# A change to a kernel

A Trainium2 kernel in raw Bass. Each change is traced through the code before it is run; then its result is given, and at the end why.

## The inputs

From the reference program:

~~~python
D_MODEL = 1024
BATCH = 1
SEQ = 256
DEPTH = 2
CTX_LEN = 256
GRID_W = 64
N_HEADS = 16
HEAD_DIM = D_MODEL // N_HEADS
D_FF = 2816
N_MIXERS = 2
NA_KH_MAX = 8
NA_KW = 16
NA_QC = 16
NA_KBW = 2 * NA_KW
CONV_W = 3
ROPE_BASE = 10000.0
N_MOD = 9
N_NA_LAYERS = (DEPTH + N_MIXERS - 1) // N_MIXERS
N_CONV_LAYERS = DEPTH // N_MIXERS
DN_ALPHA = (2.0 * DEPTH) ** 0.25
DN_BETA = (8.0 * DEPTH) ** -0.25
LN_EPS = 1e-6
N_META = 16
CHUNK = 128
PAD = CHUNK
ROPE_THETA = 10000.0
EPS = 1e-6
LB_FLOOR = 1e-30
RET_HEADS = 4
RET_DK = 128
RET_DV = 256
HG_HEADS = 8
HG_DK = 128
HG_DV = 128
DA_HEADS = 8
DA_DH = 64
DA_DV = 2 * DA_DH
N_BRANCH = 3
BRANCH_WIDTH = 1024
Q_BLOCK = 128
MASK_VALUE = -1e30
RET_QK_W = RET_HEADS * RET_DK
RET_V_W = RET_HEADS * RET_DV
HG_K_W = HG_HEADS * HG_DK
HG_V_W = HG_HEADS * HG_DV
DA_QK_W = DA_HEADS * 2 * DA_DH
DA_V_W = DA_HEADS * DA_DV
IN_WIDTH = sum(IN_SPLITS)
F32 = jnp.float32
_drawn_inputs = setup_inputs
def setup_inputs(seed=0):
    out = dict(first_inputs(seed))
    for name, value in second_inputs(seed + 1).items():
        if name != "x":
            out[name + "_2"] = value
    return out
def setup_inputs(seed=0):
    import zlib
    import numpy as np
    out = dict(_drawn_inputs(seed))
    spreads = {}
    factors = {'na_rpb': 26.951,
     'hg_lb_2': 13.119,
     'da_subln_g_2': 4.827,
     'norm_ffn_g_2': 2.842,
     'ffn_conv_b_2': 5.51,
     'norm_final_g_2': 8.114}
    for name, (base, spread) in spreads.items():
        noise = np.random.default_rng([zlib.crc32(name.encode()), seed]).standard_normal(out[name].shape)
        drawn = base * np.exp(spread * noise) if base else spread * noise
        out[name] = jnp.asarray(drawn.astype(out[name].dtype))
    for name, factor in factors.items():
        out[name] = (out[name] * factor).astype(out[name].dtype)
    return out
~~~

## The kernel

This version passes the check below. Parts that the changes do not touch are left out, as marked.

~~~python
from contextlib import ExitStack
import math
import numpy as np
import concourse.bass as bass
from concourse import mybir
F32 = mybir.dt.float32
F32R = mybir.dt.float32r
I32 = mybir.dt.int32
ALU = mybir.AluOpType
ACT = mybir.ActivationFunctionType
AX = mybir.AxisListType
P = 128
D = 1024
KT = D // P
F = 2816
FT = F // P
SEQ = 256
CTX = 256
N_META = 16
T1 = SEQ + CTX
T2 = N_META + SEQ
DEPTH = 2
PW = 512
UW = 256
NSLOT = 4
SHALLOW = ((0, 4), (4, 4))
DEEP = ((0, 4), (4, 4), (8, 4), (12, 4), (16, 3), (19, 3))
# ... lines 28 to 34 stand in the diff
HH = 8
DH = 8
ALPHA = (2.0 * DEPTH) ** 0.25
EPS = 1e-6
IN_W = 13312
TURN = 4
CHUNKS = ((0, 128), (128, 128), (256, 16))
LEVELS = (1, 2, 4, 8, 16, 32, 64)
NEG = -1e30
COLS = {}
_at = 0
for _name, _n in (("c", 2 * KT), ("ada_b", DEPTH * 9 * KT), ("ln_g", DEPTH * 3 * KT), ("ln_b", DEPTH * 3 * KT),
                  ("mix_g", DEPTH * KT), ("ffn_g", DEPTH * KT), ("final_g", KT), ("sc_w", 3 * KT),
                  ("conv_w", DEPTH * 3 * 2 * FT), ("conv_b", DEPTH * 2 * FT), ("hg_lb", DEPTH * KT),
                  ("subln", DEPTH), ("lam", DEPTH * 4)):
    COLS[_name] = _at
    _at += _n
NCOL = _at
C1 = {"ident": 0, "rot": 128, "cos": 256, "sin": 512, "colmask": 768, "fold": 832}
# ... lines 54 to 84 left out
def second_constants():
# ... lines 86 to 99 left out
    reset = np.ones(T2, np.float32)
    reset[[t0 for t0, _ in CHUNKS]] = 0.0
# ... lines 102 to 110 left out
def gemm_steps(w):
    steps = []
    def add(name, units, src, layer=0, t0=0, T=SEQ, kch=SHALLOW, unroll=False):
# ... lines 114 to 127 left out
    for layer in range(DEPTH):
# ... lines 129 to 149 left out
    for layer in range(DEPTH):
        w_in = w["w_in_2"][layer]
        for n, kinds in enumerate(((("store", 4, 0, 0), ("store", 4, 1024, 8), ("gate", 4, 2048, 16)),
# ... lines 153 to 164 left out
            add("mgate", 4, plain(w_in, 10240 + n * D), layer, T=T2)
            steps[-1]["n"] = n
            steps[-1]["begun"] = 2
            add("branch", 4, plain(w["w_branch_2"][layer, n]), layer, T=T2)
# ... lines 169 to 176 left out
    for s in steps:
        s["U0"], s["S0"] = U, S
# ... lines 179 to 181 left out
def part_hosts():
    return [S0 + x * n // parts for S0, n, parts in ADA_HOSTS for x in range(parts)]
HOST = part_hosts()
def ada_parts(S):
    return [A for A in range(ADA_PARTS) if HOST[A] == S] if isinstance(S, int) else ()
def turn_host(t):
    return HOST[4 * TURN * t - 1]
RPB_W = 128
def two_block_kernel(nc, w, tokens, meta, cols_d, const1_d, const2_d, rpb_d, rpb_skew, out_d):
    steps, n_chunks = gemm_steps(w)
    ctx = ExitStack()
    with ctx:
        def sem(name):
            return ctx.enter_context(nc.semaphore(name))
# ... lines 196 to 206 left out
        R = Region(base)
# ... lines 208 to 215 left out
        ones = R.take("ones", [P, P])
# ... lines 217 to 219 left out
        RS = R.take("RS", [P, 2, T1])
# ... lines 221 to 258 left out
        NT = Region(A4.at - 4 * (NH * 6 * GRID_W + CTX) - 4 * KT * T1)
        SB = NT.take("SB", [P, 4, T1])
        PT = NT.take("PT", [P, 4, T1])
# ... lines 262 to 268 left out
        B = Region(common_end)
        H = B.take("H", [P, KT, T2])
# ... lines 271 to 281 left out
        EX = B.take("EX", [P, KT, T2])
        MI = B.take("MI", [P, 24, T2])
        MJ = B.take("MJ", [P, 8, T2])
        MG = B.take("MG", [P, 8, T2])
        assert B.at <= arena - 4 * NC2 - 96
        QB = Region(oh_at).take("QB", [P, KT, T2])
# ... lines 288 to 299 left out
        TN = Region(b_inner).take("TN", [P, KT, T2])
        PS = ctx.enter_context(nc.psum_tensor("PS", [P, 8, PW], F32))
# ... lines 302 to 313 left out
        s_free = sem("units_evacuated")
# ... lines 315 to 331 left out
        s_rdev = sem("rdev_ready")
# ... lines 333 to 337 left out
        ACTS = {"glu": 1, "cgate": 1, "gate": 1, "forget": 2, "mgate": 1, "conv": 3}
# ... lines 339 to 351 left out
        def ahead(s, i, p):
            nch = len(s["kch"])
            for c in range(nch):
                S = s["S0"] + 2 * nch * i + nch * p + c + NSLOT
# ... lines 356 to 382 left out
        def unit_of(S):
            s = next(s for s in reversed(steps) if s["S0"] <= S)
            return s["U0"] + (S - s["S0"]) // len(s["kch"])
# ... lines 386 to 388 left out
        for A in range(ADA_PARTS):
            before = previous(A)
            due = HOST[before] + 4 if before is not None else {PSG: 47, PRS: 47, TAIL: 71}.get(part_slot[A], 1)
            issue.append(max([due] + issue[-1:]))
        assert all(at <= HOST[A] + 4 for A, at in enumerate(issue))
# ... lines 394 to 396 left out
        def col(name, n=0, w=1):
            return cols[:, bass.ds(COLS[name] + n, w)]
        def flat(ap):
            return ap.rearrange("p a t -> p (a t)")
        def bc(ap, n):
            return bass.AP(ap.tensor, ap.offset, [ap.ap[0], [0, n], *ap.ap[1:]])
        def sm(name, c=0):
            names = ("ag", "ag_", "gate", "gate_", "xg", "xb", "ab", "ab_", "lbm0", "lbm1", "olb0", "olb1",
                     "sub", "lam", "t0", "t1", "t2", "t3")
            at = names.index(name + "_" * c) * KT
            return small[:, at:at + KT]
        def smcol(name, n, c=0, w=1):
            names = ("ag", "ag_", "gate", "gate_", "xg", "xb", "ab", "ab_", "lbm0", "lbm1", "olb0", "olb1",
                     "sub", "lam", "t0", "t1", "t2", "t3")
            return small[:, bass.ds(names.index(name + "_" * c) * KT + n, w)]
        turns_done, pairs_done = [0], [0]
        SUM_BANK, VAR_BANK, COL_BANK, ROW_BANK = 4, 5, 5, 6
        def bank(p, j, n=1):
            return PS[:, 2 * p + j:2 * p + j + n, :]
        def ones_pair(b, src, T, v):
# ... lines 417 to 422 stand in the diff
            for k in range(n):
                last = nc.tensor.matmul(dst, ones[:], src[:, k, :], start=(k == 0), stop=(k == n - 1))
            return last
        def merge_room(n, u):
            if n == 0:
                return MG[:, 2 * u:2 * u + 2, :]
            if n == 2:
                return GR[:, 2 * u:2 * u + 2, :]
            return GR1[:, 2 * u:2 * u + 2, :] if u < 3 else GR2[:, :, :]
        def early_bank(n, u):
            return ((4, 6), (6, 6), (0, 2))[n][u]
        def gate_room(s, n):
            if s["name"] == "gate" and s["tile"] == 16:
                return MI[:, bass.ds(16 + n, 2), :]
            return MG[:, bass.ds(n, 2), :]
        s_nvt = sem("na_values_transposed")
        s_nvc = sem("na_values_copied")
        s_nrot = sem("na_rotated")
        s_nrc = sem("na_rope_cosine_parts")
        s_nr1 = sem("na_sin_part")
        s_nr2 = sem("na_roped")
        s_ns = sem("na_scores")
        s_nm = sem("na_biased_and_max")
        s_ne = sem("na_exp")
        s_nr = sem("na_sum_inverse")
        s_nw = sem("na_even_probs")
# ... lines 449 to 454 stand in the diff
        s_vt = sem("values_transposed")
        s_vc = sem("values_copied")
        s_rot = sem("rotated")
        s_rope1 = sem("sin_part")
        s_rope2 = sem("roped")
        s_dec = sem("decay_ready")
        s_ropec = sem("rope_cosine_parts")
        s_rs = sem("ret_scores")
        s_rd = sem("ret_scores_decayed")
        s_lamp = sem("lambda_products")
        s_lams = sem("lambda_sums")
        s_lame = sem("lambda_exps")
        s_ds = sem("da_scores")
        s_dx = sem("da_masked_and_max")
        s_de = sem("da_exp")
        s_dw = sem("da_weights")
        s_dt = sem("da_weights_transposed")
        s_dp = sem("da_values_summed")
# ... lines 473 to 499 left out
        s_rrd = sem("rms_rdev")
        s_modd_final = sem("rms_scaled_final")
        s_rmod = sem("rms_scaled")
# ... lines 503 to 505 left out
        ident = con1[:, 0:P]
# ... lines 507 to 524 left out
        def pair_rdev(n, v):
            if n == 0:
                return bc(MJ[:, v, :], 2)
# ... lines 528 to 542 left out
        def tail_high(act, layer, n, v):
            act.wait_ge(s_ot, pair_first(layer, n) + v + 1)
            nc.scalar.copy(OH[:, 2 * v:2 * v + 2, :], EX[:, 2 * v:2 * v + 2, :]).then_inc(s_oth, 1)
# ... lines 546 to 558 left out
        def values_pe(pe, s, n):
# ... lines 560 to 565 left out
            for f in range(KT):
                last = nc.tensor.transpose(PS[0:wd, 4 + f // 4, (f % 4) * P:(f % 4 + 1) * P],
                                           src[:, f, t0:t0 + wd], ident)
            last.then_inc(s_vt, 1)
        def values_act(act, s, n):
            t0, wd = CHUNKS[n]
            act.wait_ge(s_vt, 3 * (3 * s["layer"] + s["values"]) + n + 1)
            nc.scalar.copy(VT[0:wd, n, :].rearrange("p (a t) -> p a t", a=2), PS[0:wd, 4:6, :]).then_inc(s_vc, 1)
# ... lines 574 to 602 left out
        def ret_pe(pe, layer, U_end, early):
            pe.wait_ge(s_free, U_end + 2)
# ... lines 605 to 693 left out
        def lambda_pe(pe, layer):
            pe.wait_ge(s_lamp, layer + 1)
            nc.tensor.matmul(PS[:, 6, 0:2], ones[:], sm("t0")[:, 0:2], start=True, stop=True).then_inc(s_lams, 1)
# ... lines 697 to 703 left out
        def lambda_dve(dve, link, layer):
# ... lines 705 to 708 left out
            link(nc.vector.tensor_scalar(sm("sub")[:, 0:1], col("subln", layer), 1.0 - lambda_init, None, ALU.mult))
        def da_pe(pe, s, U_end, early):
            layer = s["layer"]
            pe.wait_ge(s_free, U_end + 2)
            u0, hh0 = DU * layer, tail_first(layer, 2)
            rope_pe(pe, s, (14, 15), U_end + 2)
# ... lines 715 to 765 left out
        def da_act(act, layer, early_split, early_gate):
            u0, hh0 = DU * layer, tail_first(layer, 2)
            for t in range(DU + 8):
                if 5 <= t < DU + 5:
# ... lines 770 to 781 left out
                    last = nc.scalar.copy(wt[:, 0:full * P].rearrange("p (c t) -> p c t", c=full)[:, :, 0:wd],
                                          PS[:, 4, 0:full * P].rearrange("p (c t) -> p c t", c=full)[:, :, 0:wd])
                    if n == 2:
                        last = nc.scalar.copy(wt[0:N_META, 2 * P:2 * P + wd], PS[0:N_META, 4, 2 * P:2 * P + wd])
# ... lines 786 to 796 left out
                if t >= 7 and (t - 7) % 3 == 2:
                    h = (t - 7) // 3
                    act.wait_ge(s_o, hh0 + h + 1)
                    nc.scalar.copy(EX[:, h, :], PS[:, 5 + h % 2, 0:T2])
# ... lines 801 to 810 left out
                if t >= 8 and (t - 8) % 3 == 2:
                    h = (t - 8) // 3
                    act.wait_ge(s_oms, hh0 + h + 1)
                    nc.scalar.copy(MI[:, 16 + h, :], PS[:, 7, 0:T2]).then_inc(s_osum, 1)
# ... lines 815 to 871 left out
        Q_, CBT, K_ = MI[:, 0:8, :], MI[:, 8:16, :], MI[:, 16:24, :]
# ... lines 873 to 918 left out
        def hg_pe(pe, layer, U_end, early):
            pe.wait_ge(s_free, U_end + 2)
# ... lines 921 to 935 left out
            for n in range(2):
                for h in range(HH):
                    last = nc.tensor.transpose(PS[:, 2 * n + h // 4, (h % 4) * P:(h % 4 + 1) * P],
                                               K_[:, h, n * P:(n + 1) * P], ident)
# ... lines 940 to 950 left out
            def outs(v):
                if v == 3:
                    pe.wait_ge(s_free, U_end + 4)
# ... lines 954 to 963 left out
            def square_sums(v):
                pe.wait_ge(s_osq, u0 + v + 1)
                for x in range(2):
                    last = nc.tensor.matmul(PS[:, hg_out_bank(v) + x, 0:T2], ones[:], QB[:, 2 * v + x, :],
# ... lines 968 to 994 left out
        def hg_act(act, layer, early_split, early_gate):
# ... lines 996 to 1004 left out
            for n in range(2):
                act.wait_ge(s_ht, t + LEVEL_PE + n + 1)
                nc.scalar.copy(KDT[:, n, :].rearrange("p (a t) -> p a t", a=2),
# ... lines 1008 to 1023 left out
        def hg_pool_first(pool, layer, U_end):
            pool.wait_ge(s_free, U_end + 2)
            nc.gpsimd.memset(AM[:], 0.0).then_inc(s_hp, 1)
            left_exponents(pool, layer, 0)
        def left_exponents(pool, layer, n):
# ... lines 1029 to 1034 left out
            left, _, _ = halves((EX, MJ)[n % 2][:], LEVELS[n])
            cl, _, ref = halves(CBT, LEVELS[n])
# ... lines 1037 to 1075 left out
        def right_exponents(dve, layer, n):
# ... lines 1077 to 1082 left out
            _, er, _ = halves((EX, MJ)[n % 2][:], LEVELS[n])
            _, cr, ref = halves(CBT, LEVELS[n])
            nc.vector.tensor_tensor(er, cr, ref, ALU.subtract).then_inc(s_hr, 1)
        def level_operands(dve, layer, n):
            s = LEVELS[n]
            el, er, _ = halves((EX, MJ)[n % 2][:], s)
            kl, _, _ = halves(K_, s)
            _, qr, _ = halves(Q_, s)
            bl, br, _ = halves((QB, QB1)[n % 2][:], s)
# ... lines 1092 to 1096 left out
        def hg_dve(dve, link, layer, early_split, early_gate):
            t, d, a, p = HT * layer, HDV * layer, HAC * layer, HPO * layer
            def pick_scores():
# ... lines 1100 to 1102 left out
                for c, (t0, wd) in enumerate(CHUNKS):
                    mask = con2[0:wd, m:m + wd].bitcast(I32)
                    if c < 2:
                        for g in range(2):
                            last = nc.vector.copy_predicated(AM[:, 4 * g:4 * g + 4, t0:t0 + wd], bc(mask, 4),
                                                             PS[:, 2 * c + g, :].rearrange("p (h t) -> p h t", h=4))
                    else:
                        last = nc.vector.copy_predicated(AM[0:wd, :, t0:t0 + wd], bc(mask, HH),
                                                         PS[0:wd, 4, 0:HH * wd].rearrange("p (h t) -> p h t", h=HH))
                last.then_inc(s_hk, 1)
            def pick_level(n, c):
# ... lines 1114 to 1120 left out
                for t0, wd, src in parts:
                    src = src.rearrange("p a (h t) -> p (a h) t", t=wd)
                    mask = con2[0:wd, m:m + wd].bitcast(I32)
                    last = nc.vector.copy_predicated(right_half(AM[0:wd, :, t0:t0 + wd], s),
                                                     bc(right_half(mask, s), HH), right_half(src, s))
# ... lines 1126 to 1180 left out
        NU = 4 * KT
# ... lines 1182 to 1194 left out
        def na_values_pe(pe, h):
# ... lines 1196 to 1200 left out
            for f in range(4):
                last = nc.tensor.transpose(PS[:, SUM_BANK, f * P:(f + 1) * P], NVT[:, 4 * a + f, n * P:(n + 1) * P],
                                           ident)
            last.then_inc(s_nvt, 1)
        def na_values_act(act, h):
            n, a = divmod(h, 2)
            act.wait_ge(s_nvt, h + 1)
            nc.scalar.copy(NV[:, n, a * PW:(a + 1) * PW], PS[:, SUM_BANK, :]).then_inc(s_nvc, 1)
        def na_rope_dve(dve, i):
            sin = bc(con1[:, C1["sin"]:C1["sin"] + SEQ], 2)
            x, rot = na_tiles(i), RS[:, i % 2, :].rearrange("p (a t) -> p a t", a=2)
            dve.wait_ge(s_nrot, i + 1)
            nc.vector.tensor_tensor(rot, PS[:, COL_BANK, :].rearrange("p (a t) -> p a t", a=2), sin,
                                    ALU.mult).then_inc(s_nr1, 1)
            dve.wait_ge(s_nr1, i + 1)
            dve.wait_ge(s_nrc, i + 1)
            nc.vector.tensor_tensor(x, x, rot, ALU.add).then_inc(s_nr2, 1)
        def na_bias_dve(dve, heads):
            dve.wait_ge(s_bias, 16 * 12)
            tb = TB[:, heads, :, :].rearrange("p h j c -> p (h j) c")
            colmask = con1[:, C1["colmask"]:C1["colmask"] + GRID_W]
            nc.vector.tensor_tensor(tb, tb, bc(colmask, 6 * (heads.stop - heads.start)), ALU.add)
        def na_pe(pe, U_end):
            pe.wait_ge(s_free, U_end + 2)
            pe.wait_ge(s_mod, ADA // TURN)
# ... lines 1226 to 1231 stand in the diff
                    if j >= 2:
                        pe.wait_ge(s_nm, 2 * j - 2)
                    for hl in range(2):
# ... lines 1235 to 1244 stand in the diff
                        for hl in range(2):
                            last = nc.tensor.matmul(PS[64 * hl:64 * hl + 64, 6 + hp % 2, qt * P:(qt + 1) * P],
                                                    NV[:, c, (2 * hp + hl) * HD:(2 * hp + hl + 1) * HD],
# ... lines 1248 to 1262 stand in the diff
            return SB[:, u % 6, :] if u % 6 < 4 else SB2[:, u % 6 - 4, :]
        def na_act(act):
            act.wait_ge(s_lb, 1)
            e = small[:, 15 * KT:17 * KT]
            nc.scalar.activation(e, e, ACT.Exp).then_inc(s_lbe, 1)
# ... lines 1268 to 1277 stand in the diff
                    nc.scalar.activation(sb(u), sb(u), ACT.Exp, bias=nst[:, u % 6, 0:1], scale=-1.0,
                                         accum_out=nst[:, u % 6, 1:2]).then_inc(s_ne, 1)
                if t >= 11 and (t - 11) % 4 == 3:
                    hp = (t - 11) // 4
                    act.wait_ge(s_no, 2 * hp + 2)
                    nc.scalar.copy(XH[:, hp, 0:SEQ], PS[:, 6 + hp % 2, 0:SEQ]).then_inc(s_no_high, 1)
        def na_dve(dve, link):
            a0, a1 = col("hg_lb", 0, KT), col("hg_lb", KT, KT)
            link(nc.vector.tensor_tensor(sm("t0"), a0, a1, ALU.max))
            link(nc.vector.tensor_tensor(sm("t1"), a0, sm("t0"), ALU.subtract))
            nc.vector.tensor_tensor(sm("t2"), a1, sm("t0"), ALU.subtract).then_inc(s_lb, 1)
            nc.vector.memset(TBZ[:, NH * 6 * GRID_W:], 0.0)
            na_rope_dve(dve, 7)
            for t in range(NU + 12):
                if 2 <= t < NU + 2:
                    u = t - 2
                    dve.wait_ge(s_ne, u + 1)
                    nc.vector.reciprocal(nst[:, u % 6, 2:3], nst[:, u % 6, 1:2]).then_inc(s_nr, 1)
                    if u % 2:
                        dve.wait_ge(s_nr, u + 1)
                        nc.vector.tensor_scalar(sb(u), sb(u), nst[:, u % 6, 2:3], None, ALU.mult).then_inc(s_nwd, 1)
                if t < NU:
                    hd, qt = 2 * (t // 4) + t % 2, t // 2 % 2
                    dve.wait_ge(s_ns, t + 1)
                    if t >= 6:
                        dve.wait_ge(s_nt, t - 5)
                    at = (6 * hd + 2 - 2 * qt) * GRID_W
                    b = TBZ[:, at:at + SEQ]
                    b = bass.AP(b.tensor, b.offset, [b.ap[0], [NH * 6 * GRID_W - at, 2], [1, SEQ]])
                    bk = score_bank(t)
# ... lines 1308 to 1314 stand in the diff
        def na_low(dve, hp):
            dve.wait_ge(s_no_high, hp + 1)
            nc.vector.tensor_tensor(XL[:, hp, 0:SEQ], PS[:, 6 + hp % 2, 0:SEQ], XH[:, hp, 0:SEQ].bitcast(F32),
                                    ALU.subtract).then_inc(s_no_low, 1)
        def na_pool(pool):
            cos = bc(con1[:, C1["cos"]:C1["cos"] + SEQ], 2)
            for i in range(KT):
                pool.wait_ge(s_nrot, i + 1)
                nc.gpsimd.tensor_tensor(na_tiles(i), na_tiles(i), cos, ALU.mult).then_inc(s_nrc, 1)
            for u in range(0, NU, 2):
                pool.wait_ge(s_nr, u + 1)
                nc.gpsimd.tensor_scalar(sb(u), sb(u), nst[:, u % 6, 2:3], None,
                                        ALU.mult).then_inc(s_nw, 1)
        def rms_squares(m):
            return SQ if m and m % 2 == 0 else TN
        def rms_pe_pair(pe, m, v):
            if m and v == 3:
                pe.wait_ge(s_sqacc, 5 * m)
                nc.tensor.matmul(PS[:, VAR_BANK, 0:T2], ones[:], rms_squares(m)[:, 0, :], start=True, stop=False)
            pe.wait_ge(s_rsq, 4 * m + v + 1)
            last = ones_pair(VAR_BANK, rms_squares(m), T2, v)
            if v == 3:
                last.then_inc(s_rsum, 1)
        def rms_act_pair(act, m, v, U_end):
            k = slice(2 * v, 2 * v + 2)
            if m:
                act.wait_ge(s_free, U_end + v - 1)
            nc.scalar.activation(rms_squares(m)[:, k, :], H[:, k, :], ACT.Square).then_inc(s_rsq, 1)
        def rms_act(act, m):
            act.wait_ge(s_rsum, m + 1)
            nc.scalar.activation(RS[:, 0, 0:T2], PS[:, VAR_BANK, 0:T2], ACT.Ln, bias=epsc[:, 0:1],
                                 scale=1.0 / D).then_inc(s_rln, 1)
            act.wait_ge(s_rln, m + 1)
            nc.scalar.activation(RS[:, 1, 0:T2], RS[:, 0, 0:T2], ACT.Exp, scale=-0.5).then_inc(s_rrd, 1)
            if m < 4:
                for k in range(0, KT, 2):
                    act.wait_ge(s_rmod, KT * m + k + 2)
# ... lines 1352 to 1363 stand in the diff
                                            ALU.subtract).then_inc(s_rxl, 1)
        block = ctx.enter_context(nc.Block())
        @block.sync
        def _(sp):
            def ada_src(n, c):
                layer, i = divmod(n, ADA // DEPTH)
                v = w["ada_w"][layer].rearrange("(k p) n -> p k n", p=P)
                return [v[:, 2 * c + x, PW * i:PW * i + PW] for x in range(2)]
            def load(dst, loaded, parts):
                for src, ks, ns in parts:
                    sp.dma_start(dst[:, ks, ns], src).then_inc(loaded, 16)
            def load_ada(dst, loaded, n, c):
                for x, src in enumerate(ada_src(n, c)):
                    d = dst[:, 2 * x:2 * x + 2, :].rearrange("p a n -> p (a n)")
                    sp.dma_start(d, src).then_inc(loaded, 16)
            def load_part(A):
                slot, before = part_slot[A], previous(A)
                if before is not None:
                    sp.wait_ge(s_ada, 4 * ADA_FIRST + before + 1)
                elif slot == PSG:
                    sp.wait_ge(s_hl, FT + 2)
                elif slot == TAIL:
                    sp.wait_ge(s_chunk, steps[2]["S0"] + 4)
# ... lines 1387 to 1389 left out
            def load_unit(s, u, p, S0):
                for c, (k0, nk) in enumerate(s["kch"]):
                    S, slot = S0 + c, slot_of(s, p, c)
# ... lines 1393 to 1400 left out
            for s in steps:
                nch = len(s["kch"])
                if rolled(s):
                    with sp.Fori(0, s["units"] // 2) as i:
                        for p in range(2):
                            load_unit(s, 2 * i + p, p, s["S0"] + nch * (2 * i + p))
                else:
                    for u in range(s["units"]):
                        load_unit(s, u, u % 2, s["S0"] + nch * u)
            sp.wait_ge(s_modd_final, KT)
            sp.dma_start(out_d, TN[:, :, N_META:T2]).then_inc(s_out, 16)
            sp.wait_ge(s_out, 16)
        @block.tensor
        def _(pe):
            for _ in range(4):
                pe.sem_inc(s_chunk, 1)
            norms = rmss = 0
# ... lines 1418 to 1455 left out
            def early_chunk(s, x):
                u, c = divmod(x, 2)
                S, b = s["S0"] + x, early_bank(s["n"], u)
# ... lines 1459 to 1469 left out
            for n_step, s in enumerate(steps):
# ... lines 1471 to 1477 left out
                elif name in ("store", "gate", "forget", "mgate", "conv"):
                    mh, ml = NHh, NHl
                elif name == "branch":
# ... lines 1481 to 1483 left out
                def rows_ready(u, c, k_end):
                    if not rolled(s) and u:
                        return
                    if name in ("glu", "v", "cgate"):
                        pe.wait_ge(s_xl, 2 * norms + c + 1)
                    if name == "branch":
                        pe.wait_ge(s_tail_low, pair_first(s["layer"], s["n"]) + 2 * c + 2)
                    if s.get("after_rms"):
                        pe.wait_ge(s_rxl, 2 * rmss + c - 1)
# ... lines 1493 to 1498 left out
                def gemm_unit(u, p, S, slot0):
                    kch = s["kch"]
                    for c, (k0, nk) in enumerate(kch):
# ... lines 1502 to 1506 left out
                        for j in range(2):
                            out = bank(p, j)[:, :, 0:T].rearrange("p a n -> p (a n)")
# ... lines 1509 to 1523 left out
                def sum_pair(v):
                    pe.wait_ge(s_acc, 5 * (norms + 1))
                    nc.tensor.matmul(PS[:, SUM_BANK, 0:T], ones[:], row_acc(T), start=True, stop=False)
                    pe.wait_ge(s_free, s["U0"] + v + 3)
                    return ones_pair(SUM_BANK, X, T, v)
                U_end, nch = s["U0"] + s["units"], len(s["kch"])
                if rolled(s):
                    with pe.Fori(0, s["units"] // 2) as i:
                        for p in range(2):
                            gemm_unit(2 * i + p, p, s["S0"] + nch * (2 * i + p), slot_of(s, p, 0))
                else:
                    if s.get("norm") and norms == 0:
                        pe.wait_ge(s_ones, 1)
                    for u in range(s.get("begun", 0), s["units"]):
                        gemm_unit(u, u % 2, s["S0"] + nch * u, slot_of(s, u % 2, 0))
                        if s["U0"] + u - 1 in turn_unit:
                            ada_columns(turn_unit.index(s["U0"] + u - 1))
                        if s.get("at") == 9216 and u == 1:
                            lambda_pe(pe, s["layer"])
                        if s.get("at") == 7168 and u == 0:
                            pe.wait_ge(s_lame, s["layer"] + 1)
                        if s.get("values") is not None and u < 3:
                            values_pe(pe, s, u)
                        if u in s.get("rope", ()):
# ... lines 1548 to 1553 stand in the diff
                        pe.wait_ge(s_sq, 4 * norms + v + 1)
# ... lines 1555 to 1567 stand in the diff
                    (ret_pe, hg_pe, da_pe)[s["mixer"]](pe, s if s["mixer"] == 2 else s["layer"], U_end,
                                                       lambda x: early_chunk(steps[n_step + 1], x))
        @block.scalar
        def _(act):
            norms = rmss = 0
            def split_high(S, slot, nk):
                act.wait_ge(s_raw[slot], 8 * (S - slot) + 32)
                act.wait_ge(s_chunk, S + 1)
                nc.scalar.copy(high[:, slot, 0:nk, :], raw[:, slot, 0:nk, :]).then_inc(s_high, 1)
            def split_x_high(m):
                for k in range(0, KT, 2):
                    act.wait_ge(s_modd, KT * m + k + 2)
                    T = T1 if m < 2 else SEQ
                    nc.scalar.copy(XH[:, k:k + 2, 0:T], TQ[:, k:k + 2, 0:T]).then_inc(s_xh, 1)
            def residual_rows(m, T):
                for k in range(KT):
                    dst = X[:, k, 0:T] if m < 5 else H[:, k, N_META:T2]
                    nc.scalar.activation(dst, TC[:, k, 0:T], ACT.Identity, bias=sm("xb")[:, k:k + 1],
# ... lines 1586 to 1595 left out
            def early_high(x, s):
                split_high(s["S0"] + NSLOT + x, x, 4)
            def early_sigmoid(u, s):
                b = early_bank(s["n"], u)
                act.wait_ge(s_chunk, s["S0"] + 2 * u + 6)
                nc.scalar.activation(merge_room(s["n"], u), PS[:, b:b + 2, 0:T2], ACT.Sigmoid).then_inc(s_act, 1)
            for n_step, s in enumerate(steps):
                name, T = s["name"], s["T"]
                def epilogue(u, p):
                    U = s["U0"] + u
                    done = s["S0"] + len(s["kch"]) * (u + 1) + 4
                    if name == "glu":
                        act.wait_ge(s_hl, s["hid0"] + u + 1)
                        act.wait_ge(s_chunk, done)
                        nc.scalar.activation(SG[:, p:p + 1, 0:T], bank(p, 0)[:, :, 0:T],
                                             ACT.Sigmoid).then_inc(s_act, 1)
                    elif name == "cgate":
                        act.wait_ge(s_chunk, done)
                        act.wait_ge(s_free, U + 1)
                        nc.scalar.copy(SG[:, p:p + 1, 0:T], bank(p, 0)[:, :, 0:T]).then_inc(s_act, 1)
                    elif name in ("gate", "mgate"):
                        act.wait_ge(s_chunk, done)
                        room = merge_room(s["n"], u) if name == "mgate" else gate_room(s, 2 * u)
                        nc.scalar.activation(room, bank(p, 0, 2)[:, :, 0:T],
                                             ACT.Sigmoid).then_inc(s_act, 1)
                    elif name == "forget":
                        act.wait_ge(s_chunk, done)
                        ps = bank(p, 0, 2)[:, :, 0:T]
# ... lines 1624 to 1626 left out
                    elif name == "conv":
# ... lines 1628 to 1630 left out
                        for j in range(2):
                            ft = FT * j + u
                            nc.scalar.activation(CB[:, 2 * p + j:2 * p + j + 1, :], bank(p, j)[:, :, 0:T], ACT.Identity,
                                                 bias=col("conv_b", s["layer"] * 2 * FT + ft),
                                                 scale=col("conv_w", (3 * s["layer"] + 2) * 2 * FT + ft)
                                                 ).then_inc(s_act, 1)
                def conv_high(u, p):
                    act.wait_ge(s_gb, s["gb0"] + u + 1)
                    nc.scalar.copy(G2H[:, bass.ds(u, 1), :], SG2[:, 2 + p:3 + p, :]).then_inc(s_hh, 1)
                def second(u, p):
                    U = s["U0"] + u
                    if name == "glu":
                        act.wait_ge(s_free, U + 3)
                        nc.scalar.copy(GH[:, bass.ds(u, 1), 0:T], SG[:, p:p + 1, 0:T]).then_inc(s_hh, 1)
                    elif name == "bgate":
                        act.wait_ge(s_free, U + 3)
                        nc.scalar.copy(GH[:, bass.ds(2 * u, 2), 0:T],
# ... lines 1648 to 1652 left out
                    elif name == "add":
                        rms_act_pair(act, rmss, u, s["U0"] + 4)
# ... lines 1655 to 1678 left out
                    level_exps(act, s["layer"], 0)
                if s.get("norm"):
                    m = norms
# ... lines 1682 to 1686 left out
                    nc.scalar.activation(RS[:, 0, 0:T], PS[:, VAR_BANK, 0:T], ACT.Ln, bias=epsc[:, 0:1],
                                         scale=1.0 / D).then_inc(s_ln, 1)
                    act.wait_ge(s_ln, m + 1)
                    nc.scalar.activation(RS[:, 1, 0:T], RS[:, 0, 0:T], ACT.Exp, scale=-0.5).then_inc(s_rdev, 1)
# ... lines 1691 to 1698 left out
                    norms += 1
                    if norms == 6:
# ... lines 1701 to 1705 left out
                        rmss = 1
                if s.get("rms"):
                    rms_act(act, rmss)
                    rmss += 1
# ... lines 1710 to 1715 left out
                if name == "branch" and s["n"] == 2:
                    for hf in range(2):
                        k = slice(4 * hf, 4 * hf + 4)
                        act.wait_ge(s_yadd, 8 * s["layer"] + 2 * hf + 6)
                        nc.scalar.copy(NHh[:, k, :], Y[:, k, :]).then_inc(s_yh, 1)
        @block.vector
        def _(dve):
# ... lines 1723 to 1727 left out
            norms = rmss = 0
            for _ in range(4):
                dve.sem_inc(s_low, 1)
            for _ in range(2):
# ... lines 1732 to 1740 left out
            def columns(m):
                layer, r = divmod(m, 3)
                ng = (layer * 3 + r - 1) if m else None
                for c in range(2 if m < 2 else 1):
                    shift, scale, _ = vectors(m, c)
                    link(nc.vector.tensor_scalar(sm("ag", c), scale, 1.0, None, ALU.add))
                    if m:
                        link(nc.vector.tensor_tensor(sm("ab", c), sm("ag", c), col("ln_b", ng * KT, KT), ALU.mult))
                        link(nc.vector.tensor_tensor(sm("ab", c), sm("ab", c), shift, ALU.add))
                        link(nc.vector.tensor_tensor(sm("ag", c), sm("ag", c), col("ln_g", ng * KT, KT), ALU.mult))
# ... lines 1751 to 1756 left out
            def modulate(m, src, T, before=None):
                def rows(hf):
                    if before:
                        before(hf)
                    for k in range(4 * hf, 4 * hf + 4):
# ... lines 1762 to 1766 left out
                def x_low(hf):
                    k = slice(4 * hf, 4 * hf + 4)
                    dve.wait_ge(s_xh, 4 * m + 2 * hf + 2)
# ... lines 1770 to 1789 left out
            def ada_modulation(t):
# ... lines 1791 to 1793 left out
                bias = col("ada_b", 4 * TURN * t, 4 * TURN).rearrange("p (x j) -> p x j", j=4)
# ... lines 1795 to 1799 left out
            nc.vector.memset(ones[:], 1.0).then_inc(s_ones, 1)
# ... lines 1801 to 1817 left out
            def early_low(x, s):
                split_low(s["S0"] + NSLOT + x, x, 4)
# ... lines 1820 to 1823 left out
            for n_step, s in enumerate(steps):
# ... lines 1825 to 1827 left out
                def epilogue(u, p):
                    U = s["U0"] + u
                    done = s["S0"] + len(s["kch"]) * (u + 1) + 4
                    if name == "glu":
                        glu_hidden(u, p)
                    elif name == "res":
                        dve.wait_ge(s_chunk, done)
                        if u == 0:
                            dve.wait_ge(s_res, KT * (norms + 1))
                        for j in range(2):
                            for c in range(T // SEQ):
                                t = slice(c * SEQ, (c + 1) * SEQ)
                                x = X[:, bass.ds(2 * u + j, 1), t]
                                last = nc.vector.scalar_tensor_tensor(x, bank(p, j)[:, :, t],
# ... lines 1842 to 1844 left out
                    elif name in ("q", "k", "v"):
                        dve.wait_ge(s_chunk, done)
                        ps = bank(p, 0, 2)[:, :, 0:T]
# ... lines 1848 to 1852 left out
                    elif name == "cgate":
                        f = bass.ds(u, 1)
                        dve.wait_ge(s_act, s["act0"] + u + 1)
                        nc.vector.tensor_tensor(UP[:, f, 1:SEQ + 1], SG[:, p:p + 1, 0:T],
                                                bank(p, 1)[:, :, 0:T], ALU.mult).then_inc(s_free, 1)
                        dve.wait_ge(s_free, U + 3)
                        for tap in range(3):
                            w_tap = col("sc_w", tap * KT + u)
# ... lines 1861 to 1868 left out
                    elif name == "bgate":
                        dve.wait_ge(s_chunk, done)
                        dve.wait_ge(s_hl, s["hid0"] + u + 1)
                        nc.vector.tensor_tensor(SG[:, p, :].rearrange("p (a t) -> p a t", a=2),
                                                CV[:, bass.ds(2 * u, 2), :],
                                                bank(p, 0, 2)[:, :, 0:T], ALU.mult).then_inc(s_free, 1)
                    elif name == "store":
                        dve.wait_ge(s_chunk, done)
                        dst = MJ[:, bass.ds(2 * u, 2), :] if s["tile"] == 24 else MI[:, bass.ds(s["tile"] + 2 * u, 2), :]
                        nc.vector.tensor_copy(dst, bank(p, 0, 2)[:, :, 0:T]).then_inc(s_free, 1)
                    elif name == "gate":
                        dve.wait_ge(s_act, s["act0"] + u + 1)
                        d = gate_room(s, 2 * u)
                        nc.vector.tensor_tensor(d, d, bank(p, 0, 2)[:, :, 0:T], ALU.mult).then_inc(s_free, 1)
                    elif name in ("forget", "mgate"):
# ... lines 1884 to 1889 left out
                    elif name == "branch":
                        dve.wait_ge(s_chunk, done)
                        f = slice(2 * u, 2 * u + 2)
                        ps = bank(p, 0, 2)[:, :, 0:T]
# ... lines 1894 to 1899 left out
                    elif name == "add":
                        dve.wait_ge(s_chunk, done)
                        f = bass.ds(2 * u, 2)
                        nc.vector.tensor_tensor(H[:, f, :], H[:, f, :], bank(p, 0, 2)[:, :, 0:T],
                                                ALU.add).then_inc(s_free, 1)
                    elif name == "conv":
                        for j in range(2):
                            ft = FT * j + u
                            ps = bank(p, j)
                            dve.wait_ge(s_act, s["act0"] + 3 * u + j + 1)
                            for tap in (1, 0):
                                sh = 2 - tap
                                c = CB[:, 2 * p + j:2 * p + j + 1, sh:T2]
                                ins = nc.vector.scalar_tensor_tensor(
                                    c, ps[:, :, 0:T2 - sh], col("conv_w", (3 * s["layer"] + tap) * 2 * FT + ft), c,
# ... lines 1915 to 1921 left out
                    if name == "conv":
                        dve.wait_ge(s_act, s["act0"] + 3 * u + 3)
                        nc.vector.tensor_tensor(SG2[:, p:p + 1, :], SG2[:, p:p + 1, :], CB[:, 2 * p:2 * p + 1, :],
                                                ALU.mult).then_inc(s_mid, 1)
                        dve.wait_ge(s_mid, s["mid0"] + 4 * u + 4)
                        dve.wait_ge(s_hl, s["hid0"] + u + 1)
                        nc.vector.tensor_tensor(SG2[:, 2 + p:3 + p, :], SG2[:, p:p + 1, :],
                                                CB[:, 2 * p + 1:2 * p + 2, :], ALU.mult).then_inc(s_gb, 1)
                def glu_hidden(u, p):
                    sg = SG[:, p:p + 1, 0:T]
                    dve.wait_ge(s_act, s["act0"] + u + 1)
                    nc.vector.tensor_tensor(sg, sg, bank(p, 0)[:, :, 0:T], ALU.mult).then_inc(s_mid, 1)
                    dve.wait_ge(s_mid, s["mid0"] + u + 1)
                    nc.vector.tensor_tensor(sg, sg, bank(p, 1)[:, :, 0:T], ALU.mult).then_inc(s_free, 1)
                between = None
                if name == "gate" and s["tile"] == 32:
                    def between():
                        hg_cumulate(dve, link, s["layer"])
                        right_exponents(dve, s["layer"], 0)
                def after(u):
                    if u in s.get("pairs", ()):
                        na_rope_dve(dve, s["pairs"][u])
                    if s["S0"] <= HOST[-1]:
                        ada_turns(s["U0"] + u)
                    if s.get("at") == 9216 and u == 0:
                        lambda_products(s["layer"])
                    if s.get("at") == 9216 and u == 3:
                        lambda_dve(dve, link, s["layer"])
                    if u in s.get("rope", ()):
                        rope_dve(dve, s, s["rope"][u])
                    if name == "k" and u == 3:
                        na_bias_dve(dve, slice(0, 12))
                    if name == "q" and u == 0:
                        na_bias_dve(dve, slice(12, NH))
                behind(dve, s, split_low, epilogue, second, between, None if rolled(s) else after)
                if s is steps[0]:
                    dve.wait_ge(s_mod, 2)
                    gates(0)
                if name == "gate" and s["tile"] == 32:
                    level_operands(dve, s["layer"], 0)
                if s.get("norm"):
                    m = norms
                    dve.wait_ge(s_sum, m + 1)
                    for q in range(4):
                        k = slice(2 * q, 2 * q + 2)
                        nc.vector.scalar_tensor_tensor(TC[:, k, 0:T], bc(PS[:, SUM_BANK, 0:T], 2), -1.0 / D,
# ... lines 1968 to 1973 left out
                    link(nc.vector.tensor_scalar(sm("xg"), col("ln_g", m * KT, KT), al, None, ALU.mult))
                    link(nc.vector.tensor_scalar(sm("xb"), col("ln_b", m * KT, KT), al, None, ALU.mult))
                    dve.wait_ge(s_cen, 4 * (m + 1))
                    dve.wait_ge(s_rdev, m + 1)
                    def standardise(hf):
                        k = slice(4 * hf, 4 * hf + 4)
                        return nc.vector.tensor_tensor(TC[:, k, 0:T], TC[:, k, 0:T], bc(RS[:, 1, 0:T], 4), ALU.mult)
                    if m < 5:
                        modulate(m + 1, TC, T, lambda hf: link(standardise(hf)))
# ... lines 1983 to 1985 left out
                    norms += 1
                    if norms == 6:
                        rms_dve(dve, 0, "mix_g", 0)
                        rmss = 1
                if s.get("rms"):
                    rms_dve(dve, rmss, *s["rms"])
                    rmss += 1
# ... lines 1993 to 1998 left out
                if name == "branch" and s["n"] == 2:
                    for hf in range(2):
                        k = slice(4 * hf, 4 * hf + 4)
                        dve.wait_ge(s_yh, 2 * s["layer"] + hf + 1)
# ... lines 2003 to 2005 left out
        def _(pool):
# ... lines 2007 to 2048 left out
            norms = rmss = 0
            for s in steps:
                U_end = s["U0"] + s["units"]
                if s.get("norm"):
                    add_rows(s, norms)
                    norms += 1
                if s.get("rms"):
                    rmss += 1
                    add_squares(rmss)
# ... lines 2058 to 2065 left out
                if s["name"] == "res" and s["layer"] == 0 and s["r"] == 0:
                    pool.wait_ge(s_free, U_end + 2)
                    pool.wait_ge(s_xl, 4)
                    pool.wait_ge(s_skew_out, 16)
                    for j in range(6):
                        pool.wait_ge(s_free, U_end + 3 + j)
# ... lines 2072 to 2077 left out
                if s["name"] == "res" and s["layer"] == 1 and s["r"] == 2:
                    pool.wait_ge(s_free, U_end + 2)
                    pool.dma_start(H[:, :, 0:N_META], meta).then_inc(s_meta, 16)
# ... lines 2081 to 2085 left out
                if s["name"] == "forget":
                    hg_pool_first(pool, s["layer"], U_end)
# ... lines 2088 to 2121 left out
~~~

## The check

Each version is built for the chip and then run in the instruction-level simulator with its race detector on. The run must end, and the outputs must be finite and agree with the reference within bounds. A version can fail by a data race, a semaphore race, a deadlock, NaN or inf, wrong values, a read of memory that it has not written, or a refusal by the build. The simulator fills memory that was never written with NaN and refuses most reads of bytes that still belong to an earlier tile.

## Change 1, to the kernel above

~~~diff
--- before.py
+++ after.py
@@ -28,7 +28,7 @@
 ADA = DEPTH * 9 * D // PW
 ADA_FIRST = 4
 ADA_PARTS = 4 * (ADA - ADA_FIRST)
-ADA_HOSTS = ((0, 32, 80), (44, 24, 24), (68, 16, 16), (84, 4, 8))
+ADA_HOSTS = ((0, 32, 80), (44, 24, 24), (68, 16, 24))
 NH, HD = 16, 64
 GRID_W, GRID_H = 64, SEQ // 64
 RH = 4
@@ -417,6 +417,10 @@
             for k in (2 * v, 2 * v + 1):
                 last = nc.tensor.matmul(PS[:, b, 0:T], ones[:], src[:, k, 0:T], start=(k == 0), stop=(k == KT - 1))
             return last
+        def keep_busy(pe, n, bank=2):
+            for _ in range(n):
+                nc.tensor.matmul(PS[:, bank, 0:2 * P].rearrange("p (a t) -> p a t", a=2), ones[:], bc(ident, 2),
+                                 start=True, stop=True)
         def row_acc(T):
             return ACC[:, T1 - T:T1]
         def ones_sum(dst, src, n):
@@ -449,6 +453,7 @@
         s_nwd = sem("na_odd_probs")
         s_nt = sem("na_probs_transposed")
         s_nc = sem("na_probs_copied")
+        s_ncd = sem("na_probs_copied_by_dve")
         s_no = sem("na_heads_out")
         s_no_high = sem("na_out_high")
         s_no_low = sem("na_out_low")
@@ -1226,6 +1231,10 @@
             na_rope_pe(pe, 7)
             pe.wait_ge(s_nr2, KT)
             pe.wait_ge(s_nvc, KT)
+            def copied(u):
+                pe.wait_ge(s_nc, u + 1 - (u + 3) // 4)
+                if u:
+                    pe.wait_ge(s_ncd, (u + 3) // 4)
             for j in range(NU // 2 + 4):
                 if j < NU // 2:
                     hp, qt = j // 2, j % 2
@@ -1235,10 +1244,19 @@
                         r = slice(64 * hl, 64 * hl + 64)
                         nc.tensor.matmul(PS[:, score_bank(2 * j + hl), :], NQ[r, hp, qt * P:(qt + 1) * P],
                                          NK[r, hp, :], start=True, stop=True).then_inc(s_ns, 1)
+                if 3 <= j < NU // 2 + 3:
+                    for u in (2 * j - 6, 2 * j - 5):
+                        pe.wait_ge(s_nwd if u % 2 else s_nw, u // 2 + 1)
+                        if u >= 2:
+                            copied(u - 2)
+                        for c in range(4):
+                            last = nc.tensor.transpose(PS[:, 2 + u % 2, c * P:(c + 1) * P],
+                                                       sb(u)[:, c * P:(c + 1) * P], ident)
+                        last.then_inc(s_nt, 1)
                 if j >= 4:
                     v = j - 4
                     hp, qt = v // 2, v % 2
-                    pe.wait_ge(s_nc, 2 * v + 2)
+                    copied(2 * v + 1)
                     if qt == 0 and hp >= 2:
                         pe.wait_ge(s_no_low, hp - 1)
                     for c in range(4):
@@ -1248,15 +1266,6 @@
                                                     PT[:, (2 * v + hl) % 4, c * P:(c + 1) * P],
                                                     start=(c == 0), stop=(c == 3))
                     last.then_inc(s_no, 1)
-                if 3 <= j < NU // 2 + 3:
-                    for u in (2 * j - 6, 2 * j - 5):
-                        pe.wait_ge(s_nwd if u % 2 else s_nw, u // 2 + 1)
-                        if u >= 2:
-                            pe.wait_ge(s_nc, u - 1)
-                        for c in range(4):
-                            last = nc.tensor.transpose(PS[:, 2 + u % 2, c * P:(c + 1) * P],
-                                                       sb(u)[:, c * P:(c + 1) * P], ident)
-                        last.then_inc(s_nt, 1)
         def score_bank(t):
             return (0, 1, 4, 5)[t % 4]
         def sb(u):
@@ -1268,10 +1277,11 @@
             for t in range(NU + 12):
                 if 7 <= t < NU + 7:
                     u = t - 7
-                    act.wait_ge(s_nt, u + 1)
-                    if u >= 4:
-                        act.wait_ge(s_no, u // 2 - 1)
-                    nc.scalar.copy(PT[:, u % 4, :], PS[:, 2 + u % 2, :]).then_inc(s_nc, 1)
+                    if u % 4 != 1:
+                        act.wait_ge(s_nt, u + 1)
+                        if u >= 4:
+                            act.wait_ge(s_no, u // 2 - 1)
+                        nc.scalar.copy(PT[:, u % 4, :], PS[:, 2 + u % 2, :]).then_inc(s_nc, 1)
                 if 1 <= t <= NU:
                     u = t - 1
                     act.wait_ge(s_nm, u + 1)
@@ -1308,7 +1318,13 @@
                     nc.vector.tensor_tensor_reduce(sb(t).rearrange("p (a n) -> p a n", a=2),
                                                    PS[:, bk, :].rearrange("p (a n) -> p a n", a=2), b, -1.0, -NEG,
                                                    ALU.add, ALU.min, nst[:, t % 6, 0:1]).then_inc(s_nm, 1)
-                if t == NU + 4:
+                if 7 <= t < NU + 7 and (t - 7) % 4 == 1:
+                    u = t - 7
+                    dve.wait_ge(s_nt, u + 1)
+                    if u >= 4:
+                        dve.wait_ge(s_no, u // 2 - 1)
+                    nc.vector.tensor_copy(PT[:, u % 4, :], PS[:, 2 + u % 2, :]).then_inc(s_ncd, 1)
+                if t == NU + 8:
                     hg_bounds(dve, link)
                 if t >= 11 and (t - 11) % 4 == 3:
                     na_low(dve, (t - 11) // 4)
@@ -1352,12 +1368,12 @@
                     nc.scalar.copy(NHh[:, k:k + 2, :], TN[:, k:k + 2, :]).then_inc(s_rxh, 1)
         def rms_dve(dve, m, name, layer):
             dve.wait_ge(s_rrd, m + 1)
-            for k in range(KT):
-                out = s_rmod if m < 4 else s_modd_final
-                nc.vector.scalar_tensor_tensor(TN[:, k, :], H[:, k, :], col(name, layer * KT + k), RS[:, 1, 0:T2],
-                                               ALU.mult, ALU.mult).then_inc(out, 1)
-            if m < 4:
-                for hf in range(2):
+            for hf in range(2):
+                for k in range(4 * hf, 4 * hf + 4):
+                    out = s_rmod if m < 4 else s_modd_final
+                    nc.vector.scalar_tensor_tensor(TN[:, k, :], H[:, k, :], col(name, layer * KT + k),
+                                                   RS[:, 1, 0:T2], ALU.mult, ALU.mult).then_inc(out, 1)
+                if m < 4:
                     k = slice(4 * hf, 4 * hf + 4)
                     dve.wait_ge(s_rxh, 4 * m + 2 * hf + 2)
                     nc.vector.tensor_tensor(NHl[:, k, :], TN[:, k, :], NHh[:, k, :].bitcast(F32),
@@ -1548,6 +1564,7 @@
                             rope_pe(pe, s, s["rope"][u], s["U0"] + u + 2)
                 if s.get("norm"):
                     sum_pair(3).then_inc(s_sum, 1)
+                    keep_busy(pe, 3)
                     if norms == 0:
                         pe.wait_ge(s_mod, sum(U is None or U + 1 < U_end for U in turn_unit))
                     for v in range(4):
@@ -1555,13 +1572,29 @@
                         last = ones_pair(VAR_BANK, TQ, T, v)
                     last.then_inc(s_var, 1)
                     norms += 1
+                    keep_busy(pe, 4)
+                    pe.wait_ge(s_rdev, norms)
+                    keep_busy(pe, 6)
                     if norms == 6:
                         for v in range(4):
                             rms_pe_pair(pe, rmss, v)
                         rmss += 1
+                        keep_busy(pe, 5)
+                        pe.wait_ge(s_rrd, rmss)
+                        keep_busy(pe, 5)
                 if s.get("rms"):
+                    pe.wait_ge(s_free, U_end + 2)
+                    keep_busy(pe, 2)
                     rms_pe_pair(pe, rmss, 3)
                     rmss += 1
+                    if rmss < 5:
+                        keep_busy(pe, 5)
+                        pe.wait_ge(s_rrd, rmss)
+                        keep_busy(pe, 5)
+                if name == "mgate" and s["n"] == 2:
+                    keep_busy(pe, 7, 6)
+                if name == "branch" and s["n"] == 2:
+                    keep_busy(pe, 7, 6)
                 if name == "q":
                     na_pe(pe, U_end)
                 if "mixer" in s:
~~~

### Trace

1. Hunks in order.
 - `ADA_HOSTS`: 24 parts on chunks 68..83; the entry at 84 goes.
 - `keep_busy`: dummy matmuls of `ones` by `bc(ident, 2)` into columns 0:256 of bank 2 or 6.
 - New semaphore `s_ncd`; `copied(u)` replaces the `s_nc` waits; the PE transposes move ahead of the value matmuls.
 - ACT skips copies with u % 4 == 1; DVE does them into `PT` from bank 3. `hg_bounds` moves to t = 40.
 - `rms_dve` runs four rows, then the low half, twice.
 - PE gains `keep_busy` calls and waits on `s_rdev`, `s_rrd`, `s_free`.

2. Part count. `ADA` = 2*9*1024/512 = 36, so `ADA_PARTS` = 4*32 = 128. Old 80+24+16+8 = 128; new 80+24+24 = 128. `HOST[127]` = 68 + 23*16//24 = 83, `HOST[111]` = 72 (old 87 and 75). `HOST` stays monotone, so `HOST[before] + 4` cannot exceed `HOST[A] + 4`. The constant 71 fits every A >= 104, where `HOST[A] + 4` >= 72. How `part_slot` is filled is left out.

3. Turns. `ada_columns` follows the gemm of the unit after the hosting one. The last turn moves from chunk 87 to chunk 83, so two units earlier, and DVE follows the same table through `ada_turns`. Could the ada columns meet the NA rope in `COL_BANK`? On DVE `after(u)` runs `na_rope_dve` before `ada_turns`. The PE rope calls and their waits are left out, so this stays a residual risk and no finding. The visible `pe.wait_ge(s_mod, ADA // TURN)` in `na_pe` still gets its 9.

4. `copied(u)` arithmetic. Copies by DVE among 0..u number (u+3)//4: u=0 gives 0, u=1 gives 1, u=4 gives 1, u=5 gives 2, u=29 gives 8. ACT copies are u+1 less that: 1, 1, 4, 4, 22. Each semaphore is raised by one engine only, in its program order. The counts are exact.

5. PE order against DVE, first trips. j=3: transposes u=0,1 need `s_nw` >= 1 and `s_nwd` >= 1; DVE gives the second at t=3. j=4: u=2,3 need `copied(0)` (ACT, t=7) and `copied(1)` (DVE, t=8). DVE at t=8 needs `s_ns` >= 9, which the scores of j=4 give before those transposes, and `s_nt` >= 3, which u=2 gives before u=3 asks for `copied(1)`. There is no cycle there.

6. Middle trip, j=6: scores 12,13; u=6 needs `copied(4)`, u=7 needs `copied(5)`, the DVE copy at t=12. DVE at t=12 wants `s_ne` >= 11, `s_ns` >= 13, `s_nt` >= 7, then `s_nt` >= 6 and `s_no` >= 1. `s_nt` = 7 comes from u=6, queued ahead of u=7; `s_no` = 1 comes from j=4. ACT copy 4 at t=11 needs `s_no` >= 1 as well. With values still first, v=2 would wait for `copied(5)` while DVE waited for u=6 behind it; the moved block removes that cycle.

7. Last trips. j=18: u=31 needs `copied(29)`, DVE at t=36, inside t < 39 and with 29 % 4 == 1. That copy needs `s_nt` >= 30 (j=17) and `s_no` >= 13 (j=16). Ahead of it, `na_low(5)` at t=34 needs `s_no_high` 6, ACT at t=34 on `s_no` >= 12, which is v=11 at j=15. `na_low(7)` comes at t=42 after `s_no` 16. PE's `s_no_low` wait at j=2hp+4 asks for `na_low(hp-2)`, at t=2j-2. All terminate.

8. Memory of the copies. u % 4 == 1 always uses bank 3 and `PT` slot 1. Transpose u+2 rewrites bank 3 only after `copied(u)`. Slot 1 is rewritten only when `s_no` >= u//2-1, so v = u//2-2, which read u-4, is done. DVE on bank 3 beside ACT on bank 2 is two banks; the Trainium skill's PSUM page makes a collision a matter of bank and quadrant. Values wait for `copied(2*v + 1)`, which covers both heads on both semaphores.

9. `hg_bounds` at t=40: its inputs come from `s_lb` and `s_lbe`, raised near the start, and its users come in the second block. The move only delays it within the same queue.

10. `rms_dve`. First half: rows 0..3 raise `s_rmod` to 8m+4; ACT copies k=0 and k=2 on 8m+2 and 8m+4, raising `s_rxh` to 4m+2, exactly the wait for hf=0. hf=1 asks 4m+4 after 8m+8. For m=4 neither side makes the low parts. `k` changes from slice to integer again at each `for`, so the name is sound.

11. `keep_busy` in the norm, bank 2. `sum_pair(3)` waited `s_free` >= U0+6, which is the two starting credits plus four units, so bank 2 has been evacuated. Sum and variance are in 4 and 5, untouched by a `start=True` in bank 2, since the clear covers one bank only. The next gemm into bank 2 is on the same engine; the tensor engine page says matmuls complete in program order.

12. Added waits. `s_rdev` >= norms: ACT raises it after `s_var`, already issued. `s_rrd` >= rmss comes after `s_rsum`, raised by v == 3. The next gemm needed the rows derived from these anyway, through `s_xl` or `s_rxl`. `rmss < 5` skips only the final norm. `s_free` >= U_end+2 is reached by the DVE adds alone, which need no later PE work. No new cycle appears.

13. Bank 6 after `mgate` and `branch` with n == 2. The attention mixer puts odd heads in bank 6, and ACT copies them: `EX[:, h, :], PS[:, 5 + h % 2, 0:T2]`. Could the head 7 copy still be reading? PE's square sums for that head raise `s_oms` before `mgate`; their squares come from the head output on the far side of that copy. The exact line is left out. The early merge banks are 0..3, the sums bank 7. After `branch`, only gemm banks 0..3 are in use in PSUM.

14. Operands. `ones` already multiplies `sm("t0")`, and `ident` lies in `con1`, which DVE reads as plain data, so the types fit. Output and moving operand are both 2 by 128. Is `con1` loaded before the first norm's dummies? `ident` serves NA after that norm; the load and its PE wait are left out, so this remains open but gives no shown fault.

15. Weighing. No printed line produces a fault. The riskiest new access is DVE's copy of bank 3 into `PT`, closed by `dve.wait_ge(s_nt, u + 1)`, `dve.wait_ge(s_no, u // 2 - 1)` and `copied(u - 2)`. Residual doubt lies in the earlier last turn beside the rope in bank 5, and in the first `ident` read. The forecast is a pass.

Verdict before the run: it passes the check (chance of passing: 70 in 100).

### Result

The version deadlocked.

~~~text
DeadlockException: Deadlock detected!
simulate(): machine quiescent with 22 timeline(s) still parked — deadlock:
  core 0 I-19241: parked on SemWait { wait: SyncWait { sync_type: semaphore, id: 124, ant_name: Some("chunks_multiplied"), wait_mode: sem_ge_imm, wait_value: Some(92), wait_reg: None }, receive_overhead_ns: 8 }
  core 0 I-22797: parked on SemWait { wait: SyncWait { sync_type: semaphore, id: 124, ant_name: Some("chunks_multiplied"), wait_mode: sem_ge_imm, wait_value: Some(92), wait_reg: None }, receive_overhead_ns: 7 }
  core 0 I-26713: parked on SemWait { wait: SyncWait { sync_type: semaphore, id: 152, ant_name: Some("na_rotated"), wait_mode: sem_ge_imm, wait_value: Some(5), wait_reg: None }, receive_overhead_ns: 35 }
[cut]
~~~

## Trying a fix

The cut message shows two waits for `chunks_multiplied` at 92 and one for `na_rotated` at 5. Four initial credits make 92 the end of chunk 87, in `q` unit 1. `HOST[-1]` fell from 87 to 83, the last unit of `k`; PE therefore issues the last `ada_columns` after `q` unit 0. DVE calls `ada_turns` only under `s["S0"] <= HOST[-1]`, and `q` has `S0` 84. The new `ADA_HOSTS` makes that test false, so likely `s_mod` never reaches 9, and the fifth rotation, likely placed between chunks 86 and 87, waits for it in `COL_BANK`. `na_pe` would need 9 anyway. A repair must admit the step holding the unit after the last host; mending the DVE guard keeps the new schedule.

~~~diff
--- before.py
+++ after.py
@@ -1975,5 +1975,5 @@
                     if u in s.get("pairs", ()):
                         na_rope_dve(dve, s["pairs"][u])
-                    if s["S0"] <= HOST[-1]:
+                    if s["U0"] <= unit_of(HOST[-1]) + 1:
                         ada_turns(s["U0"] + u)
                     if s.get("at") == 9216 and u == 0:
~~~

`unit_of(83) + 1` equals the `U0` of `q`, so DVE now offers its units to `ada_turns`, matching PE's `U - 1` rule; no later step is admitted. `s_mod` should reach 9 and release the rotations. The new risk is the last turn meeting the rope of `q` unit 0 in bank 5, whose waits are left out. A similar guard elsewhere, or a fault in the dummy matmuls, could still show, but the shifted order resembles the earlier one. Chance of passing: 72 in 100.

The patched version passed the check.

The pass confirms that the guard was the fault: `unit_of(HOST[-1]) + 1` equals the `U0` of `q`, so DVE serves the last turn there. The patch cures it and gives up nothing of the change. That the fifth rotation sits between chunks 86 and 87 and waits for `s_mod` stays a guess at left-out lines. No hunk of the change was tested alone, and the patched version was not run on a chip.

## Why change 1 failed

A semaphore wait can end only if the increments that it counts are issued. Where a table decides on which unit each engine does its part, the engines have to agree for the table in use. The PE picks the unit for the columns from `turn_unit`, with no guard on the step; DVE tested the start of a step against the last host. The two agree only while the step that holds the unit after the last host starts no later than that host. Before the change 84 <= 87 held, because the entry `(84, 4, 8)` put the last host inside that step. A chip would hang too: the Trainium skill's page on debugging hangs lists unsatisfiable semaphore waits among the usual causes.

The trace in hindsight. Step 3 went wrong: "DVE follows the same table through `ada_turns`" and "still gets its 9". It assumed that the call is always reached, though the printed guard depends on the very constant that step 2 had recomputed. Step 3 also stated that columns follow the hosting unit by one, and `SHALLOW` puts a unit boundary after chunk 83. Comparing 84 with 83 would have shown the skipped turn.

The arithmetic of step 2 (128 parts, `HOST[127]` = 83, `HOST[111]` = 72) stands. Step 15's "No printed line produces a fault" is false. The two residual doubts there, bank 5 beside the rope and the first `ident` read, concern lines that the patched version keeps; neither was reported there.

To carry over. When a schedule table is shortened, evaluate every guard that uses its last entry, and check that a consumer running one unit after the last host still falls inside the guard on each engine.
